# A change to a kernel

A Trainium2 kernel in Tile. Each change is traced through the code before it is run; then its result is given, and at the end why.

## The inputs

From the reference program:

~~~python
D_MODEL = 1024
BATCH = 1
SEQ = 1024
DEPTH = 2
CHUNK = 64
N_MIXERS = 2
N_S5 = (DEPTH + 1) // 2
N_GLA = DEPTH // 2
S5_GROUP = 16
S5_GROUPS = D_MODEL // S5_GROUP
S5_STATE = 64
DT_MIN = 1e-3
DT_MAX = 1e-1
GLA_HEADS = 4
GLA_QK = D_MODEL // 2
GLA_DK = GLA_QK // GLA_HEADS
GLA_DV = D_MODEL // GLA_HEADS
GLA_GATE_RANK = 16
GLA_GATE_TAU = 16.0
GLA_IN = 2 * GLA_QK + D_MODEL + GLA_GATE_RANK + D_MODEL
D_FF = 4 * D_MODEL
EPS = 1e-6
kernel_name = "chunk_causal_s5_gla_hybrid"
~~~

The reference program's inputs, by name, type and shape:

~~~text
x: float32 [1, 1024, 1024]
c: float32 [1, 1024]
w_ada: float32 [2, 1024, 6144]
b_ada: float32 [2, 6144]
norm_mix: float32 [2, 1024]
norm_mlp: float32 [2, 1024]
s5_a_re: float32 [1, 64, 64]
s5_a_im: float32 [1, 64, 64]
s5_log_dt: float32 [1, 64]
s5_b_re: float32 [1, 64, 64, 16]
s5_b_im: float32 [1, 64, 64, 16]
s5_c_re: float32 [1, 64, 16, 64]
s5_c_im: float32 [1, 64, 16, 64]
s5_d: float32 [1, 1024]
s5_w_glu: float32 [1, 1024, 2048]
gla_w_in: float32 [1, 1024, 3088]
gla_w_gate2: float32 [1, 16, 512]
gla_b_gate: float32 [1, 512]
gla_g_norm: float32 [1, 1024]
gla_w_out: float32 [1, 1024, 1024]
w_ff1: float32 [2, 1024, 4096]
w_ff2: float32 [2, 4096, 1024]
norm_final: float32 [1024]
~~~

## The kernel

This version passes the check below. Parts that the changes do not touch are left out, as marked.

~~~python
import math
from contextlib import ExitStack
import concourse.bass as bass
import concourse.tile as tile
from concourse import mybir
from concourse.masks import make_identity
from concourse._compat import with_exitstack
F32 = mybir.dt.float32
F32R = mybir.dt.float32r
I32 = mybir.dt.int32
AF = mybir.ActivationFunctionType
ALU = mybir.AluOpType
PSUM = bass.MemoryType.PSUM
DRAM = bass.MemoryType.DRAM
P = 128
L = 1024
D = 1024
KT = D // P
NT = L // P
FF = 4096
TAU = 8
WCOL = 1056
MAGIC = 12582912.0
EPS = 1e-6
PI = math.pi
TWO_PI = 6.283185
def _split12(v):
    m, e = math.frexp(v)
    return math.ldexp(round(math.ldexp(m, 12)), e - 12)
INV2PI = 1.0 / (2.0 * PI)
INV_A = _split12(INV2PI)
INV_B = _split12(INV2PI - INV_A)
INV_C = INV2PI - INV_A - INV_B
@with_exitstack
def trunk_kernel(ctx, tc, x, c, w_ada, b_ada, norm_mix, norm_mlp, s5_a_re, s5_a_im, s5_log_dt, s5_b_re, s5_b_im,
                 s5_c_re, s5_c_im, s5_d, s5_w_glu, gla_w_in, gla_w_gate2, gla_b_gate, gla_g_norm, gla_w_out,
                 w_ff1, w_ff2, norm_final, out, stop=None):
    nc = tc.nc
    V, S, G, T = nc.vector, nc.scalar, nc.gpsimd, nc.tensor
    cp = ctx.enter_context(tc.tile_pool(name="cp", bufs=1))
    dp = ctx.enter_context(tc.tile_pool(name="dp", bufs=1, space=DRAM))
    ps = ctx.enter_context(tc.tile_pool(name="ps", bufs=1, space=PSUM))
    wp = ctx.enter_context(tc.tile_pool(name="wp", bufs=1))
    def tt(out, a, b, op, e=None):
        (e or V).tensor_tensor(out=out, in0=a, in1=b, op=op)
    def stt(out, a, s, b, op0, op1):
        V.scalar_tensor_tensor(out=out, in0=a, scalar=s, in1=b, op0=op0, op1=op1)
    def ts(out, a, s1, op0, s2=None, op1=None, e=None):
        kw = {} if op1 is None else {"op1": op1}
        (e or V).tensor_scalar(out=out, in0=a, scalar1=s1, scalar2=s2, op0=op0, **kw)
    def act(out, a, f, **kw):
        S.activation(out=out, in_=a, func=f, **kw)
    def f32(ap):
        return ap.bitcast(F32)
    def bank(tag="mm"):
        return ps.tile([P, 512], F32, tag=tag, name=tag, bufs={"mm": 6, "tp": 2}[tag])
    def stg():
        return pools["st"].tile([P, WCOL], F32, tag="stg", name="stg", bufs=3)
    def stage(src, view=None):
        t = stg()[:, :1024]
        nc.sync.dma_start(out=t if view is None else view(t), in_=src)
        return t
    WSEQ = ["wa"] * 4 + ["mp"] * 5 + ["wa"] * 11 + (["wb"] + ["wa"] * 4) * 5 + ["wa"] * 3
    def wpair():
        pool = WSEQ.pop(0)
        nb = {"wa": 4, "mp": 5, "wb": 1}[pool]
        return [pools[pool].tile([P, WCOL], F32R, tag=t, name=t, bufs=nb) for t in ("wh", "wl")]
    def wsplit(src, view=None, n=1024):
        if src is None:
            s = stg()
            for v, p in view:
                nc.sync.dma_start(out=v(s[:, :n]), in_=p)
            view = None
        else:
            s = stage(src, view)
        h, l = wpair()
        split(h[:, :n], l[:, :n], s[:, :n])
        return (h, l) if view is None else (view(h[:, :n]), view(l[:, :n]))
    def split(h, l, s):
        act(h, s, AF.Copy)
        tt(l, s, f32(h), ALU.subtract)
    def wk():
        return wp.tile([P, 1024], F32, tag="wk", name="wk", bufs=3)
    def row(src, tag="row", bufs=3, pool="ww"):
        t = pools[pool].tile([P, 1024], F32, tag=tag, name="row", bufs=bufs)
        nc.sync.dma_start(out=t, in_=src.to_broadcast([P, 1024]))
        return t
    pools = {}
    def openp(name, side):
        pools[name] = tc.alloc_tile_pool(name=name, bufs=1, side=side, reuse_waits="tile")
        return pools[name]
    def close(*names):
        for n in names:
            pools[n].release()
    zp = openp("zp", "right")
    spb = openp("spb", "right")
    openp("st", "left")
    sp = openp("sp", "left")
    ident = cp.tile([P, P], F32, name="ident")
    make_identity(nc, ident)
    def const(v, name):
        t = cp.tile([P, 1], F32, name=name)
        G.memset(t, v)
        return t
    k_half = cp.tile([P, 8], F32, name="k_half")
    G.memset(k_half, -0.5)
    k_pi2 = const(PI / 2, "k_pi2")
    def rstd_of(ss, n, r=None):
        r = r if r is not None else wp.tile(list(ss.shape), F32, tag="rs", name="rs", bufs=4)
        ts(r, ss, 1.0 / n, ALU.mult, EPS, ALU.add)
        tt(r, r, k_half[:, :ss.shape[1]], ALU.pow, G)
        return r
    def rms(xt, junk):
        ss = wp.tile([P, 1], F32, tag="ss", name="ss", bufs=4)
        act(junk, xt, AF.Square, accum_out=ss)
        return rstd_of(ss, D)
    modr = [[dp.tile([1, D], F32, name=f"mod{i}_{j}") for j in range(6)] for i in range(2)]
    crow = sp.tile([KT, P], F32, name="crow")
# ... lines 119 to 121 left out
    csil = cp.tile([P, KT], F32, name="csil")
    act(csil, ct_ps[:, :KT], AF.Silu)
    csb = sp.tile([P, KT, 32], F32, name="csb")
    V.tensor_copy(out=csb, in_=csil.unsqueeze(2).to_broadcast([P, KT, 32]))
    ones = cp.tile([P, 32], F32, name="ones")
    G.memset(ones, 1.0)
    def ada_sum(l, j):
        acc = pools["ww"].tile([P, 1024], F32, tag="nrow", name="adacc", bufs=1)
        for kt in range(KT):
            w = stage(w_ada[l, kt * P:(kt + 1) * P, 1024 * j:1024 * (j + 1)])
            if kt == 0:
                ts(acc, w, csil[:, 0:1], ALU.mult)
            else:
                stt(acc, w, csil[:, kt:kt + 1], acc, ALU.mult, ALU.add)
        return acc
    def ada_row(l, j, acc):
        bt = wk()[:32, :]
        nc.sync.dma_start(out=bt, in_=b_ada[l:l + 1, 1024 * j:1024 * (j + 1)].to_broadcast([32, 1024]))
        for q in range(2):
            pst = bank()
            T.matmul(pst[:32, :], ones, acc[:, 512 * q:512 * (q + 1)], start=True, stop=True)
            tt(bt[:, 512 * q:512 * q + 512], pst[:32, :], bt[:, 512 * q:512 * q + 512], ALU.add)
        nc.sync.dma_start(out=modr[l][j], in_=bt[0:1, :])
    def gscale(i, j, norm):
        g = row(modr[i][j])
        n = row(norm, tag="nrow", bufs=1)
        stt(g, g, 1.0, n, ALU.add, ALU.mult)
        return g
    def norm_T(h, xt, g, sh, evac, order=(0, 1)):
        r = rms(xt, h)
        stt(h, xt, r, g, ALU.mult, ALU.mult)
        tt(h, h, sh, ALU.add, G)
        for q in order:
            pt = bank("tp")
            for k in range(4):
                T.transpose(pt[:, P * k:P * k + P], h[:, P * (4 * q + k):P * (4 * q + k + 1)], ident)
            evac(q, pt.rearrange("p (k t) -> p k t", k=4))
    def mm3(pst, ah, al, bh, bl, first, last, **kw):
        T.matmul(pst, ah, bh, start=first, stop=False, **kw)
        T.matmul(pst, ah, bl, start=False, stop=False, **kw)
        T.matmul(pst, al, bh, start=False, stop=last, **kw)
    x0 = x[0].rearrange("(c t) d -> c t d", t=TAU)
    def big():
        return wp.tile([P, NT, D], F32, tag="big", name="big", bufs=1)
    xb = big()
    NG2 = 32
    NB = 3
    NU = 3
    prow = sp.tile([96, P], F32, name="prow")
    nc.sync.dma_start(out=prow[0:32, :], in_=s5_a_re[0].rearrange("(q r) p -> q (r p)", r=2))
    nc.sync.dma_start(out=prow[32:64, :], in_=s5_a_im[0].rearrange("(q r) p -> q (r p)", r=2))
    ldt = sp.tile([96, 2], F32, name="ldt")
# ... lines 174 to 176 left out
    drow = sp.tile([8, P], F32, name="drow")
    nc.sync.dma_start(out=drow, in_=s5_d[0:1, :].rearrange("o (b d) -> (o b) d", d=P))
    Eb = [spb.tile([P, 2, 4, 2, P], F32, name=f"Eb{i}") for i in range(NB)]
# ... lines 180 to 187 left out
    arow = sp.tile([24, P], F32, name="arow")
# ... lines 189 to 191 left out
    for kt in range(KT):
        for t in ((0, 1) if kt == 0 else (kt + 1,) if kt + 1 < TAU else ()):
            nc.sync.dma_start(out=xb[:, 7 - t, :], in_=x0[:, t, :])
        for hf in range(2):
# ... lines 196 to 198 left out
            elif n < 12:
                w = zp.tile([P, 1024], F32, tag="pz", name="wada", bufs=9)
            elif n == 15:
                w = spb.tile([P, 2, 4, P], F32, tag="LBT", name="LBT", bufs=NB).rearrange("p i q k -> p (i q k)")
            else:
                w = spb.tile([P, 8, P], F32, tag="U", name="U", bufs=NU).rearrange("p g k -> p (g k)")
# ... lines 205 to 208 left out
    par = sp.tile([P, 3, NG2], F32, name="par")
    act(par, pt[:, :96].rearrange("p (a q) -> p a q", a=3), AF.Copy)
    ar, ai, ld = par[:, 0, :], par[:, 1, :], par[:, 2, :]
    BT = sp.tile([P, NG2, 2, 16], F32, name="BT")
    CT = sp.tile([P, NG2, 2, 16], F32, name="CT")
# ... lines 214 to 222 left out
    dexp = sp.tile([8, 2, 4, 32], F32, name="dexp")
    G.memset(dexp, 0.0)
    dcol = sp.tile([P, 2, 8], F32, name="dcol")
# ... lines 226 to 230 left out
    mask = sp.tile([P, 16], F32, name="mask")
    V.tensor_reduce(out=mask, in_=ident.rearrange("k (q x) -> k x q", q=4)[:, 0:16, :], op=ALU.add,
                    axis=mybir.AxisListType.X)
    kd = dp.tile([8, 32, 8, 240], F32, name="kd")
    Ksb = [sp.tile([P, 2, 240], F32, name=f"Ks{i}") for i in range(2)]
# ... lines 236 to 243 left out
    def small(shape, dt=F32):
        n_s[0] += 1
        return sp.tile(shape, dt, name=f"s{n_s[0]}")
    def rnd(a):
        k = small(list(a.shape))
        ts(k, a, MAGIC, ALU.add)
        ts(k, k, MAGIC, ALU.subtract)
        return k
# ... lines 252 to 282 left out
    m8 = spb.tile(sh1, F32, name="m8")
# ... lines 284 to 344 left out
    def tmp(tag="tmp"):
        return (spb if tag == "tmp" else sp).tile([P, 512], F32, tag=tag, name=tag, bufs=6 if tag == "tmp" else 3)
    def cmul(orr, oi, a_r, a_i, b_r, b_i, view, e=None, tag="tmp"):
        for o, p, q, op in ((orr, b_r, b_i, ALU.subtract), (oi, b_i, b_r, ALU.add)):
            t0, t1 = view(tmp(tag)), view(tmp(tag))
            tt(t0, a_r, p, ALU.mult, e)
            tt(t1, a_i, q, ALU.mult, e)
            tt(o, t0, t1, op, e)
# ... lines 353 to 358 left out
    Ln = small([P, 8, NG2])
    ts(Ln, Lr[:, 0:8, :], -1.0, ALU.mult)
    BB = sp.tile([P, NG2, 3, 16], F32, name="BB")
    fsh = [P, NG2, 16]
    def inputs():
        cmul(BB[:, :, 0, :], BB[:, :, 1, :],
             fr[:, 0, :].unsqueeze(2).to_broadcast(fsh), fr[:, 1, :].unsqueeze(2).to_broadcast(fsh),
             BT[:, :, 0, :], BT[:, :, 1, :], lambda t: t.rearrange("p (q h) -> p q h", h=16))
        act(BB[:, :, 2, :], BB[:, :, 0, :], AF.Copy)
    pt = bank("tp")
    T.transpose(pt[:, :24], arow, ident[:24, :24])
    acol = small([P, 24])
    act(acol, pt[:, :24], AF.Copy)
    mask8 = small([P, 8])
    V.tensor_reduce(out=mask8, in_=ident.rearrange("k (g h) -> k g h", g=8), op=ALU.add, axis=mybir.AxisListType.X)
    sel = small([P, 8, 16])
    V.tensor_reduce(out=sel[:, 0, :], in_=ident.rearrange("k (g h) -> k h g", g=8), op=ALU.add,
                    axis=mybir.AxisListType.X)
    V.tensor_copy(out=sel[:, 1:8, :], in_=sel[:, 0:1, :].to_broadcast([P, 7, 16]))
    cF = small([P, 16])
    cC = small([P, 8])
    for i in range(16):
        G.memset(cF[:, i:i + 1], 8.0 * i)
    for i in range(8):
        G.memset(cC[:, i:i + 1], 128.0 * i)
    def phases(cc, n):
        sh = [P, NG2, n]
        a = small(sh)
        ccb = cc.unsqueeze(1).to_broadcast(sh)
        tt(a, thi.unsqueeze(2).to_broadcast(sh), ccb, ALU.mult)
        k = tmp()[:, :NG2 * n].rearrange("p (q n) -> p q n", n=n)
        ts(k, a, MAGIC, ALU.add)
        ts(k, k, MAGIC, ALU.subtract)
        tt(a, a, k, ALU.subtract)
        tt(k, tlo.unsqueeze(2).to_broadcast(sh), ccb, ALU.mult)
        tt(a, a, k, ALU.add)
        return a
    ph_ = {}
    rot = {}
    def rotation(b):
        sh = [P, 4, 8, 16]
        rt = zp.tile([P, 2, 512], F32, tag="pz", name="rot", bufs=9)
        a = tmp()
        a4 = a.rearrange("p (q c f) -> p q c f", q=4, c=8)
        tt(a4, ph_[8][:, 4 * b:4 * b + 4, :].unsqueeze(3).to_broadcast(sh),
           ph_[16][:, 4 * b:4 * b + 4, :].unsqueeze(2).to_broadcast(sh), ALU.add)
        k = tmp()
        ts(k, a, MAGIC, ALU.add)
        ts(k, k, MAGIC, ALU.subtract)
        tt(a, a, k, ALU.subtract)
        yield
        act(rt[:, 1, :], a, AF.Sin, scale=TWO_PI)
        act(rt[:, 0, :], a, AF.Abs)
        act(rt[:, 0, :], rt[:, 0, :], AF.Sin, scale=-TWO_PI, bias=k_pi2)
        rot[b] = rt
    zt, UU, LT, TB, XX = {}, {}, {}, {}, {}
    def feed(b, tag="tp"):
        un = wk().rearrange("p (g k) -> p g k", g=8)
        tt(un.rearrange("c g (t h) -> c t g h", h=16),
           xb[:, :, P * b:P * b + P].rearrange("c t (g h) -> c t g h", h=16),
           rs.unsqueeze(2).unsqueeze(3).to_broadcast([P, 8, 8, 16]), ALU.mult, G)
        pts = []
        for g8 in range(8):
            if g8 % 4 == 0:
                pts.append(bank(tag))
            T.transpose(pts[-1][:, P * (g8 % 4):P * (g8 % 4) + P], un[:, g8, :], ident)
        yield
        U = spb.tile([P, 8, P], F32, tag="U", name="U", bufs=NU)
        for g8 in range(8):
            act(U[:, g8, :], pts[g8 // 4][:, P * (g8 % 4):P * (g8 % 4) + P], AF.Identity,
                scale=gs[:, 1, g8, b:b + 1], bias=gs[:, 0, g8, b:b + 1])
        UU[b] = U
    def run(steps):
        for _ in steps:
            pass
    v4 = lambda t: t.rearrange("p (q k h) -> p q k h", q=4, k=8)
    def tab_e(b):
        qs = slice(4 * b, 4 * b + 4)
        sh = [P, 4, 8, 16]
        E = stg()[:, :1024].rearrange("p (i q k) -> p i q k", i=2, q=4)
        Lq = [t[:, 0:8, qs].rearrange("p k q -> p q k").unsqueeze(3).to_broadcast(sh) for t in (Lr, Li, Ln)]
        Cq = [CT[:, qs, i, :].unsqueeze(2).to_broadcast(sh) for i in range(2)]
        t = [tmp() for _ in range(4)]
        for tx, a_, b_ in ((t[0], Cq[0], Lq[0]), (t[1], Cq[1], Lq[1]), (t[2], Cq[1], Lq[2]), (t[3], Cq[0], Lq[1])):
            tt(v4(tx), a_, b_, ALU.mult)
        Ef = E.rearrange("p i q k -> p i (q k)")
        yield
        tt(Ef[:, 0, :], t[0], t[1], ALU.subtract, G)
        tt(Ef[:, 1, :], t[2], t[3], ALU.subtract, G)
        yield
        eb = Eb[b % NB]
        for r in range(2):
            rr = slice(64 * r, 64 * r + 64)
            act(eb[rr, :, :, r, :], E[rr], AF.Copy)
    def tab_lb(b):
        qs = slice(4 * b, 4 * b + 4)
        sh = [P, 4, 8, 16]
        Rq = [t[:, 1:9, qs].rearrange("p k q -> p q k").unsqueeze(3).to_broadcast(sh) for t in (Lr, Li)]
        Bq = [BB[:, qs, i, :].unsqueeze(2).to_broadcast(sh) for i in range(2)]
        LB = stg()[:, :1024].rearrange("p (i q k) -> p i q k", i=2, q=4)
        LBf = LB.rearrange("p i q (k h) -> p i q k h", k=8)
        cmul(LBf[:, 0], LBf[:, 1], Bq[0], Bq[1], Rq[0], Rq[1], v4, G, 'tmpg')
        LBT = spb.tile([P, 2, 4, P], F32, tag="LBT", name="LBT", bufs=NB)
        for i in range(2):
            pt = bank("tp")
            for q in range(4):
                T.transpose(pt[:, P * q:P * q + P], LB[:, i, q, :], ident)
            act(LBT[:, i].rearrange("p q k -> p (q k)"), pt, AF.Copy)
        LT[b] = LBT
    def tab_k(b):
        q0 = 4 * b
        eb = Eb[b % NB]
        Kp = bank("tp")
        for q in range(4):
            for i in range(2):
                T.matmul(Kp[32 * q:32 * q + 32, 0:256], BB[:, q0 + q, i:i + 2, :].rearrange("p i h -> p (i h)"),
                         eb[:, i, q].rearrange("p r k -> p (r k)"), start=(i == 0), stop=(i == 1))
        Kv = Kp[:, 0:256].rearrange("p (r k) -> p r k", r=2)
        Ks = Ksb[b % 2][:, :, 112:240]
        act(Ks[:, :, 16:], Kv[:, :, 16:], AF.Copy)
        for r in range(2):
            stt(Ks[:, r, 0:16], mask, dcol[:, r, b:b + 1], Kv[:, r, 0:16], ALU.mult, ALU.add)
        for r in range(2):
            nc.sync.dma_start(out=kd[b].rearrange("x (q r) k -> r q x k", r=2)[r], in_=Ksb[b % 2][:, r, :])
        Tb = spb.tile([P, 8, P], F32, tag="Tb", name="Tb", bufs=NB)
        k0 = kd[b, 0:16, :, 0:P]
        nc.sync.dma_start(out=Tb, in_=bass.AP(k0.tensor, k0.offset, [[16, TAU]] + [list(v) for v in k0.ap]))
        TB[b] = Tb
    def states(b):
        U, LBT = UU[b], LT[b]
        qs = slice(4 * b, 4 * b + 4)
        Sp = [bank(), bank()]
        for q in range(4):
            for i in range(2):
                for r in range(2):
                    T.matmul(Sp[i][64 * r:64 * r + 64, P * q:P * q + P], LBT[:, i, q, 64 * r:64 * r + 64],
                             U[:, 2 * q + r, :], start=True, stop=True)
        cs_, sn_ = rot[b][:, 0, :], rot[b][:, 1, :]
        W = spb.tile([P, 2, 512], F32, tag="W", name="W", bufs=1)
        t = [tmp() for _ in range(4)]
        tt(t[0], Sp[0], cs_, ALU.mult)
        tt(t[1], Sp[1], sn_, ALU.mult)
        tt(t[2], Sp[1], cs_, ALU.mult)
        tt(t[3], Sp[0], sn_, ALU.mult)
        tt(W[:, 0, :], t[0], t[1], ALU.add)
        tt(W[:, 1, :], t[2], t[3], ALU.subtract)
        R8 = spb.tile([P, 4, P], F32, tag="R8", name="R8", bufs=1)
        act(R8, m8[:, qs].unsqueeze(2).to_broadcast([P, 4, P]), AF.Copy)
        G.memset(R8[:, :, 0:1], 0.0)
        for i in range(2):
            V.tensor_tensor_scan(out=W[:, i, :], data0=R8.rearrange("p q c -> p (q c)"), data1=W[:, i, :],
                                 initial=0.0, op0=ALU.mult, op1=ALU.add)
        X = spb.tile([P, 2, 4, P], F32, tag="X", name="X", bufs=2)
        G.memset(X[:, :, :, 0:1], 0.0)
        vc = lambda a: a.rearrange("p (q c) -> p q c", q=4)[:, :, 0:127]
        t = [tmp() for _ in range(4)]
        tt(t[0], W[:, 0, :], cs_, ALU.mult)
        tt(t[1], W[:, 1, :], sn_, ALU.mult)
        tt(t[2], W[:, 1, :], cs_, ALU.mult)
        tt(t[3], W[:, 0, :], sn_, ALU.mult)
        tt(X[:, 0, :, 1:], vc(t[0]), vc(t[1]), ALU.subtract)
        XX[b] = X
        return V.tensor_tensor(out=X[:, 1, :, 1:], in0=vc(t[2]), in1=vc(t[3]), op=ALU.add)
    def output(b):
        U, Tb, X, eb = UU[b], TB[b], XX[b], Eb[b % NB]
        Yp = [bank(), bank()]
        for q in range(4):
            y = Yp[q // 2][:, 256 * (q % 2):256 * (q % 2) + 256]
            for r in range(2):
                T.matmul(y[:, P * r:P * r + P], U[:, 2 * q + r, :], Tb[:, 2 * q + r, :],
                         start=(q % 2 == 0 and r == 0), stop=False)
        for q in range(4):
            y = Yp[q // 2][:, 256 * (q % 2):256 * (q % 2) + 256]
            for i in range(2):
                T.matmul(y, X[:, i, q, :], eb[:, i, q].rearrange("p r k -> p (r k)"), start=False,
                         stop=(q % 2 == 1 and i == 1))
        z = zp.tile([P, 8, P], F32, tag="pz", name="z", bufs=9)
        zv = z.rearrange("c t (m g h) -> c m g t h", m=2, h=16)
        for m in range(2):
            ins = S.activation(out=zv[:, m], in_=Yp[m].rearrange("c (g t h) -> c g t h", g=4, t=8),
                               func=AF.Gelu_apprx_tanh)
        zt[b] = z
        return ins
    ss = small([P, 8])
    def squares(ts_):
        for t in ts_:
            act(wk(), xb[:, t, :], AF.Square, accum_out=ss[:, t:t + 1])
    with tc.manual_schedule(engines={mybir.EngineType.DVE, mybir.EngineType.Activation, mybir.EngineType.Pool}):
        inputs()
        squares((7, 6))
        e0 = tab_e(0)
        next(e0)
        ph_[16] = phases(cF, 16)
        ph_[8] = phases(cC, 8)
        e1 = tab_e(1)
        next(e1)
        tab_lb(0)
        squares((5,))
        next(e0)
        next(e0, None)
        squares((4, 3))
        run(rotation(0))
        tab_lb(1)
        squares((2,))
        rs = small([P, 8])
        run(rotation(1))
        next(e1)
        r2 = rotation(2)
        next(r2)
        squares((1, 0))
        rstd_of(ss, D, rs)
        f0 = feed(0, "mm")
        next(f0)
        mrow = tmp()
        act(mrow, abk, AF.Copy)
        pt = bank("tp")
        for k in range(4):
            T.transpose(pt[:, P * k:P * k + P], mrow[:, P * k:P * k + P], ident)
        mc = small([P, 2, 8])
        tt(mc.rearrange("p j (i k) -> p (j i) k", k=4), pt.rearrange("p (k i x) -> p i k x", k=4, x=32)[:, :, :, 0],
           acol[:, 0:16].rearrange("p (i k) -> p i k", k=4), ALU.add)
        stt(mc[:, 1, :], mc[:, 1, :], 1.0, acol[:, 16:24], ALU.add, ALU.mult)
        mx = small([P, 2, 8, 8])
        tt(mx, mc.unsqueeze(2).to_broadcast([P, 2, 8, 8]),
           mask8.unsqueeze(1).unsqueeze(3).to_broadcast([P, 2, 8, 8]), ALU.mult)
        pt = bank("tp")
        T.matmul(pt[:, 0:128], sel.rearrange("p t h -> p (t h)"), mx.rearrange("p i g b -> p (i g b)"), start=True,
                 stop=True)
        gs = small([P, 2, 8, 8])
        act(gs.rearrange("p i g b -> p (i g b)"), pt[:, 0:128], AF.Copy)
        next(f0, None)
        next(e1, None)
        next(r2, None)
    tab_k(0)
    run(feed(1))
    tab_k(1)
    for b in range(3, 8):
        run(rotation(b))
    def glu_weights(j, k2s=range(4)):
        wg = []
        for k2 in k2s:
            src = s5_w_glu[0, 2 * k2 * P:(2 * k2 + 2) * P, :].rearrange("(k p) (v n) -> p k v n", p=P, v=2)
            h, l = wsplit(None, [(lambda a, k=k: a.rearrange("p (k v n) -> p k v n", k=2, v=2)[:, k],
                                  src[:, k, :, 256 * j:256 * j + 256]) for k in range(2)])
            wg += [(h[:, 512 * k:512 * k + 512], l[:, 512 * k:512 * k + 512]) for k in range(2)]
        return wg
    for b in range(8):
        last = states(b)
        if b > 0:
            output(b - 1)
        if b + 2 < 8:
            run(feed(b + 2))
            run(tab_e(b + 2))
            tab_lb(b + 2)
            tab_k(b + 2)
        if b == 5:
            sp.release()
            openp("wa", "left")
    with tc.issue_after(last.ins):
        wg = glu_weights(0, range(3))
    last = output(7)
    with tc.issue_after(last.ins):
        wg += glu_weights(0, (3,))
    if stop == "z":
        for b in range(8):
            nc.sync.dma_start(out=out[0].rearrange("(c t) d -> c t d", t=8)[:, :, P * b:P * b + P], in_=zt[b])
        spb.release()
        zp.release()
        for n in ("wa", "st"):
            pools[n].release()
        return
    spb.release()
    openp("ww", "left")
    openp("hp", "left")
    def hT():
        return [[pools["hp"].tile([P, 4, KT, P], F32R, tag="hT", name="hT", bufs=4) for _ in range(2)] for _ in range(2)]
    zT = hT()
    def ztrans(t):
        for q in range(2):
            pt = bank("tp")
            for k in range(4):
                T.transpose(pt[:, P * k:P * k + P], zt[4 * q + k][:, t, :], ident)
            split(zT[t // 4][0][:, t % 4, 4 * q:4 * q + 4, :], zT[t // 4][1][:, t % 4, 4 * q:4 * q + 4, :],
                   pt.rearrange("p (k t) -> p k t", k=4))
    def wset(src):
        w = []
        for k2 in range(4):
            w.append(wsplit(src[2 * k2 * P:(2 * k2 + 2) * P].rearrange("(k p) n -> p k n", p=P),
                            lambda a: a.rearrange("p (k n) -> p k n", k=2)))
        return [(w[kt // 2][0][:, kt % 2, :], w[kt // 2][1][:, kt % 2, :]) for kt in range(KT)]
    def tok_mm(pst, hT_, t, w, cs=slice(None)):
        hh, hl = (hT_[t // 4][i][:, t % 4] for i in range(2))
        for kt in range(KT):
            mm3(pst, hh[:, kt, :], hl[:, kt, :], w[kt][0][:, cs], w[kt][1][:, cs], kt == 0, kt == KT - 1)
    xs1 = dp.tile([L, D], F32, name="xs1")
    def put(hT_, t):
        def evac(q, src):
            ks = slice(4 * q, 4 * q + 4)
            split(hT_[t // 4][0][:, t % 4, ks, :], hT_[t // 4][1][:, t % 4, ks, :], src)
        return evac
    def first_half(side):
        br = openp("br", side)
        return [[br.tile([P, 4, 512], F32R, name=f"{n}{q + 1}1") for n in "hl"] for q in range(2)]
    def second_half(side):
        return openp("rw", side).tile([P, 2, 4, 512], F32, name="raw")
    def put_block(R, t, xv, g, sh):
        tk = slice(P * (t % 4), P * (t % 4) + P)
        def evac(q, src):
            if t < 4:
                split(R[q][0][:, :, tk], R[q][1][:, :, tk], src)
            elif q:
                act(R[2][:, 1, :, tk], src, AF.Copy)
            else:
                tt(R[2][:, 0, :, tk], src, R[2][:, 1, :, tk], ALU.subtract)
        norm_T(stg()[:, :1024], xv, g, sh, evac, (0, 1) if t < 4 else (1, 0))
    def put_natural(hT_, t):
        def evac(q, src):
            ks = slice(4 * q, 4 * q + 4)
            for hf in range(2):
                v = [hT_[hf][i].rearrange("p T k (c t) -> p t k T c", t=TAU)[:, t, ks] for i in range(2)]
                split(v[0], v[1], src[:, :, 64 * hf:64 * hf + 64].rearrange("p k (T c) -> p k T c", c=16))
        return evac
    ztrans(0)
    ztrans(1)
    held = [pools["ww"].tile([P, 1024], F32, tag="row", name="held", bufs=3) for _ in range(2)]
    def gated(t, js, u):
        tt(u, u, gt1[:, js], ALU.mult)
        xv = xb[:, 7 - t, js]
        tt(xv, xv, u, ALU.add)
    ADA = [(0, 2), (1, 0), (0, 3), (0, 4), (0, 5), (1, 1), (1, 2), (1, 3), (1, 4), (1, 5)]
    for j in range(4):
        if j > 0:
            wg = glu_weights(j)
        js = slice(256 * j, 256 * j + 256)
        for t in range(NT):
            pst = bank()
            tok_mm(pst, zT, t, wg)
            if j == 0:
                if t + 2 < NT:
                    ztrans(t + 2)
                sg = held[t // 4][:, 256 * (t % 4):256 * (t % 4) + 256]
            else:
                sg = pools["ww"].tile([P, 256], F32, tag="sg", name="sg", bufs=3)
            if j < 3 and t in (1, 5):
                acc = ada_sum(*ADA[0])
            if j < 3 and t in (3, 7):
                ada_row(*ADA.pop(0), acc)
            act(sg, pst[:, 256:], AF.Sigmoid)
            tt(sg, pst[:, 0:256], sg, ALU.mult)
            if j > 0:
                gated(t, js, sg)
            if j == 3:
                xv = xb[:, 7 - t, :]
                if stop == "xa0":
                    nc.sync.dma_start(out=out[0].rearrange("(c t) d -> c t d", t=TAU)[:, t, :], in_=xv)
                    continue
                put_block(R, t, xv, g2, sh2)
        if j == 0:
            zp.release()
            openp("mp", "right")
            gt1 = row(modr[0][2])
            for t in range(NT):
                gated(t, js, held[t // 4][:, 256 * (t % 4):256 * (t % 4) + 256])
        if j == 2:
            g2 = gscale(0, 4, norm_mlp[0:1, :])
            sh2 = row(modr[0][3])
            pools["mp"].release()
            R = first_half("right") + [second_half("right")]
    close("hp", "ww", "wa", "st")
    if stop == "xa0":
        close("rw", "br")
        return
    NFB = FF // (2 * P)
    def mlp(i, R, xt, lay, keep, turn, finish):
        op = {}
        for n, side, tags, pad in lay:
            openp(n, side)
            if pad:
                G.memset(pools[n].tile([P, pad], F32, name="pad"), 0.0)
            for tg in tags:
                op[tg] = pools[n].tile([P, 4, 512], F32R, name=tg) if tg != "gt2" else row(modr[i][5], "gt2", 1, n)
        gt2 = op["gt2"]
        B11, B21, r12, r22 = R[0], R[1], R[2][:, 0], R[2][:, 1]
        B22, T1, T2, T3 = ((op["h" + k], op["l" + k]) for k in ("22", "1", "2", "3"))
        def rot(tag, shape, n):
            return pools[tag].tile(shape, F32R, tag=tag, name=tag, bufs=n)
        def load_a(b):
            R01 = []
            for k in range(2):
                r = wk().rearrange("p (k i f) -> p k i f", k=4, i=2)
                nc.sync.dma_start(out=r.rearrange("p k i f -> p k (i f)"),
                                  in_=w_ff1[i].rearrange("(k p) f -> p k f", p=P)[:, 4 * k:4 * k + 4,
                                                                                 256 * b:256 * b + 256])
                R01.append(r)
            r0, r1 = R01
            s = wk().rearrange("p (k i f) -> p k i f", k=4, i=2)
            if b == 0:
                tt(s, r0, r1, ALU.add, G)
            else:
                tt(s[:, :, 0], r0[:, :, 1], r1[:, :, 1], ALU.add, G)
                tt(s[:, :, 1], s[:, :, 0], r0[:, :, 0], ALU.subtract, G)
                tt(r0[:, :, 1], r0[:, :, 1], r0[:, :, 0], ALU.subtract, G)
            parts = []
            for r, tag, n in ((r0, "pA", 4), (r1, "pA", 4), (s, "pS", 3)):
                h, l = (rot(tag, [P, 4, 2, P], n) for _ in range(2))
                split(h, l, r)
                parts += [(h[:, :, k], l[:, :, k]) for k in range(2)]
            if b > 0:
                tt(r1[:, :, 0], r1[:, :, 0], s[:, :, 1], ALU.subtract, G)
                d = rot("pS", [P, 2, 4, P], 3)
                split(d[:, 0], d[:, 1], r1[:, :, 0])
                parts.append((d[:, 0], d[:, 1]))
            return parts
        def load_w2(f):
            r = wk()
            nc.sync.dma_start(out=r, in_=w_ff2[i, P * f:P * f + P, :])
            tt(r, r, gt2, ALU.mult, G)
            h, l = (rot("w2", [P, 1024], 4) for _ in range(2))
            split(h, l, r)
            return h, l
        def prod(pst, a, b, first, last):
            for k in range(4):
                mm3(pst, a[0][:, k], a[1][:, k], b[0][:, k, :], b[1][:, k, :], first and k == 0, last and k == 3,
                    skip_group_check=True)
        def activate(a2, c, sq):
            if c is sq:
                stt(sq, c, 0.0, c, ALU.max, ALU.mult)
            else:
                act(sq, c, AF.Relu)
                stt(sq, c, 0.0, sq, ALU.max, ALU.mult)
            split(a2[:, :512], a2[:, 512:], sq)
        A = load_a(0)
        for t in range(4):
            tk = slice(P * t, P * t + P)
            for (h, l), r in ((B22, r22), (T3, r12)):
                split(h[:, :, tk], l[:, :, tk], r[:, :, tk])
        def sums():
            halves = [(slice(None), slice(2 * k, 2 * k + 2)) for k in range(2)]
            for s in halves:
                tt(r12[s], f32(B11[0])[s], r12[s], ALU.subtract)
# ... lines 799 to 804 left out
            T4 = [pt.tile([P, 4, 512], F32R, name=n) for n in ("h4", "l4")]
# ... lines 806 to 812 left out
        for b in range(NFB):
# ... lines 814 to 856 left out
            else:
                A = load_a(b + 1)
# ... lines 859 to 875 left out
    def qweights(f):
        src = gla_w_in[0].rearrange("(k p) f -> p k f", p=P)[:, :, P * f:P * f + P]
        view = lambda a: a.rearrange("p (k f) -> p k f", k=KT)
        if f == 3:
            wq.append(wsplit(src, view))
            return
        h, l = (v[:, :1024] for v in wpair())
        r = wk()
        nc.sync.dma_start(out=view(r), in_=src)
        split(h, l, r)
        wq.append((view(h), view(l)))
    def turn0():
        close("pt", "br")
        for n in ("hp", "ww", "wa"):
            openp(n, "right")
        hG.append(hT())
        rows1["g"] = gscale(1, 1, norm_mix[1:2, :])
        rows1["s"] = row(modr[1][0])
        openp("nk", "right")
    def fin0(t, xv):
        if stop == "xb0":
            nc.sync.dma_start(out=out[0].rearrange("(c t) d -> c t d", t=TAU)[:, t, :], in_=xv)
            return
        nc.sync.dma_start(out=xs1.rearrange("(c t) d -> c t d", t=TAU)[:, t, :], in_=xv)
        norm_T(pools["nk"].tile([P, 1024], F32, tag="nk", name="nk", bufs=4), xv, rows1["g"], rows1["s"], put_natural(hG[0], t))
        if 1 <= t < 4:
            qweights(t - 1)
# ... lines 903 to 914 left out
    NH = 4
    qT = mp.tile([P, NH, L], F32, name="qT")
# ... lines 917 to 924 left out
    mir = mp.tile([P, P + 2], F32R, name="mir")
    act(mir, mi[:, :P + 2], AF.Copy)
    m1, ind = mir[:, :P], mir[:, P:P + 2]
    w2a = mp.tile([17, 512], F32, name="w2a")
    nc.sync.dma_start(out=w2a[0:16, :], in_=gla_w_gate2[0])
    nc.sync.dma_start(out=w2a[16:17, :], in_=gla_b_gate[0:1, :])
    w_in = gla_w_in[0]
    def queries(f, hf, th=None):
        w = wq[f]
        n = 512 if th is None else 256
        pst = bank()
        for kt in range(KT):
            hv = [hG[hf][i][:, :, kt, :] for i in range(2)]
            qo = qT[:, f, 512 * hf:512 * hf + 512]
            if th is not None:
                hv = [v.rearrange("p T (c t) -> p T c t", t=TAU)[:, :, :, 4 * th:4 * th + 4] for v in hv]
                qo = qo.rearrange("p (c t) -> p c t", t=TAU)[:, :, 4 * th:4 * th + 4]
            mm3(pst[:, :n], w[0][:, kt, :], w[1][:, kt, :], hv[0], hv[1], kt == 0, kt == KT - 1)
        act(qo, pst[:, :n] if th is None else pst[:, :n].rearrange("p (c t) -> p c t", t=4), AF.Copy,
            scale=float(P) ** -0.5)
    for th in range(2):
# ... lines 946 to 960 left out
    for k2 in range(4):
        parts = []
        for j in range(2):
            for o, n, c0 in ((0, 256, 512 + 256 * j), (256, 8, 2048 + 8 * j)):
                parts.append((lambda a, o=o, n=n, j=j: a.rearrange("p (k m) -> p k m", k=2)[:, :, 264 * j + o:264 * j + o + n],
                              w_in[2 * k2 * P:2 * k2 * P + 2 * P, c0:c0 + n].rearrange("(k p) n -> p k n", p=P)))
        h, l = wsplit(None, parts, 1056)
        wkk += [(h[:, 528 * k:528 * k + 528], l[:, 528 * k:528 * k + 528]) for k in range(2)]
    qweights(3)
    gn = row(gla_g_norm[0:1, :])
    kz = [mp.tile([P, 2, 512], F32, name=f"kz{i}") for i in range(2)]
    for i in range(2):
        G.memset(kz[i], 0.0)
    kcs = pools["ww"].tile([P, 1024], F32, tag="nrow", name="kcs", bufs=1)
    gls, gTs, e1s, decs = {}, {}, {}, {}
    def keys(t, j):
        if j == 0:
            gls[t] = mp.tile([P, 16], F32, tag="gl", name="gl", bufs=2)
        pst = bank()
        tok_mm(pst[:, 0:264], hG, t, wkk, slice(264 * j, 264 * j + 264))
        act(gls[t][:, 8 * j:8 * j + 8], pst[:, 256:264], AF.Copy)
        act(kcs[:, 512 * (t % 2) + 256 * j:512 * (t % 2) + 256 * j + 256], pst[:, 0:256], AF.Copy)
    def ranks(t):
        pt = bank("tp")
        T.transpose(pt[:16, :P], gls.pop(t), ident)
        gT = gTs[t] = mp.tile([17, P], F32, tag="gT", name="gT", bufs=2)
        G.memset(gT, 1.0)
        act(gT[0:16, :], pt[:16, :P], AF.Copy)
    def gate(t):
        zp_ = bank("tp")
        T.matmul(zp_, gTs.pop(t), w2a, start=True, stop=True)
        e1 = wk()[:, :512]
        act(e1, zp_, AF.Abs)
        act(e1, e1, AF.Exp, scale=-1.0)
        act(e1, e1, AF.Ln, bias=1.0)
        stt(e1, zp_, 0.0, e1, ALU.min, ALU.subtract)
        er = e1s[t] = pools["ww"].tile([P, 2, 512], F32R, tag="row", name="er", bufs=3)
        split(er[:, 0], er[:, 1], e1)
    def decay(t):
        er = e1s.pop(t)
# ... lines 1001 to 1009 left out
        dec = decs[t] = mp.tile([P, NH, 2], F32, tag="dec", name="dec", bufs=3)
        act(dec, ge[:, 0:8].rearrange("p (h c) -> p h c", h=NH), AF.Exp, scale=1.0 / 16.0)
        for c2 in range(2):
            cr = slice(64 * c2, 64 * c2 + 64)
            tt(kz[t % 2][cr, c2, :], kcs[cr, 512 * (t % 2):512 * (t % 2) + 512], ek[cr, :], ALU.mult)
    Ss = [None]
    def states(t):
        dec = decs.pop(t)
        Sc = []
        for c2 in range(2):
            S_new = mp.tile([P, NH, 256], F32, tag="S", name="S", bufs=2)
            for hp2 in range(2):
# ... lines 1022 to 1026 left out
                for hh in range(2):
                    h = 2 * hp2 + hh
                    if Ss[0] is None:
                        act(S_new[:, h, :], kvp[:, 256 * hh:256 * hh + 256], AF.Copy)
                    else:
# ... lines 1032 to 1036 left out
    def attend(t, Sc):
# ... lines 1038 to 1043 left out
        ssq = wp.tile([P, NH], F32, tag="ss4", name="ss4", bufs=2)
        for h in range(NH):
            o_h = op[h // 2][:, 256 * (h % 2):256 * (h % 2) + 256]
            act(pools["ww"].tile([P, 256], F32, tag="sg", name="sg", bufs=3), o_h, AF.Square, accum_out=ssq[:, h:h + 1])
# ... lines 1048 to 1053 left out
    def outgate(j, t):
        if t == 0:
            wr[j] = wset(w_in[:, 2064 + 512 * j:2576 + 512 * j])
        js = slice(512 * j, 512 * j + 512)
        pst = bank()
        tok_mm(pst, hG, t, wr[j])
        sr = wk()[:, :512]
        act(sr, pst, AF.Silu)
        tt(vo[:, t, js], vo[:, t, js], sr, ALU.mult)
# ... lines 1063 to 1098 left out
    R = first_half("left")
# ... lines 1100 to 1133 left out
    def turn1():
        rowf["n"] = row(norm_final.unsqueeze(0), "gt2", 1, "g")
    def fin1(t, xv):
        o = wk()
        r = rms(xv, o)
        stt(o, xv, r, rowf["n"], ALU.mult, ALU.mult)
        nc.sync.dma_start(out=out[0, P * t:P * t + P, :], in_=o)
# ... lines 1141 to 1143 left out
_INS = ['x', 'c', 'w_ada', 'b_ada', 'norm_mix', 'norm_mlp', 's5_a_re', 's5_a_im', 's5_log_dt', 's5_b_re', 's5_b_im',
        's5_c_re', 's5_c_im', 's5_d', 's5_w_glu', 'gla_w_in', 'gla_w_gate2', 'gla_b_gate', 'gla_g_norm', 'gla_w_out',
        'w_ff1', 'w_ff2', 'norm_final']
_OUTS = [((1, 1024, 1024), 'float32')]
def kernel(**inputs):
# ... lines 1149 to 1155 left out
    for name in _INS:
# ... lines 1157 to 1160 left out
        args.append(nc.dram_tensor(f"in_{name}_dram", a.shape, _mybir.dt.from_np(a.dtype), kind="ExternalInput").ap())
    for i, (shape, dtype) in enumerate(_OUTS):
        dt = _mybir.dt.from_np(_np.dtype(dtype))
        args.append(nc.dram_tensor(f"out_{i}_dram", shape, dt, kind="ExternalOutput").ap())
# ... lines 1165 to 1170 left out
~~~

## The check

Each version is built for the chip and then run in the instruction-level simulator with its race detector on. The run must end, and the outputs must be finite and agree with the reference within bounds. A version can fail by a data race, a semaphore race, a deadlock, NaN or inf, wrong values, a read of memory that it has not written, or a refusal by the build. The simulator fills memory that was never written with NaN and refuses most reads of bytes that still belong to an earlier tile. Tile gives a tile its slot at its first write; tiles of one tag take their slots in the order in which the code first writes them, while other ready work may be reordered; a deadlock over slots is found when the kernel is built. The race detector takes semaphore waits and drains, with what follows from them, as order. Queue order serves between TensorE's matmuls and transposes, except in the row-tile case below; on another engine it does not order a compute instruction's write after an earlier compute instruction's read, whatever the distance. It also counts as data races, when nothing orders them, two engines on one PSUM bank and 32-partition quadrant, reads included; two matmuls from different row tiles of one tiling mode into one bank and quadrant; and two Pool instructions in which different Q7 cores both read or both write the same 16 partitions, the cores being counted from each operand's start partition. A wait on an engine's compute instruction covers its earlier compute instructions. Most reads of SBUF or PSUM bytes last written under another tensor's name are refused, padding included.

## Change 1, to the kernel above

~~~diff
--- before.py
+++ after.py
@@ -556,24 +556,29 @@
         squares((5,))
         next(e0)
         next(e0, None)
-        squares((4, 3))
+        squares((4,))
+        tab_k(0)
+        squares((3,))
         run(rotation(0))
-        tab_lb(1)
+        next(e1)
         squares((2,))
+        run(rotation(1))
+        squares((1, 0))
         rs = small([P, 8])
-        run(rotation(1))
-        next(e1)
-        r2 = rotation(2)
-        next(r2)
-        squares((1, 0))
         rstd_of(ss, D, rs)
+        next(e1, None)
         f0 = feed(0, "mm")
         next(f0)
+        tab_lb(1)
+        run(rotation(2))
+        run(rotation(3))
         mrow = tmp()
         act(mrow, abk, AF.Copy)
         pt = bank("tp")
         for k in range(4):
             T.transpose(pt[:, P * k:P * k + P], mrow[:, P * k:P * k + P], ident)
+        r4 = rotation(4)
+        next(r4)
         mc = small([P, 2, 8])
         tt(mc.rearrange("p j (i k) -> p (j i) k", k=4), pt.rearrange("p (k i x) -> p i k x", k=4, x=32)[:, :, :, 0],
            acol[:, 0:16].rearrange("p (i k) -> p i k", k=4), ALU.add)
@@ -585,15 +590,15 @@
         T.matmul(pt[:, 0:128], sel.rearrange("p t h -> p (t h)"), mx.rearrange("p i g b -> p (i g b)"), start=True,
                  stop=True)
         gs = small([P, 2, 8, 8])
+        next(r4, None)
         act(gs.rearrange("p i g b -> p (i g b)"), pt[:, 0:128], AF.Copy)
         next(f0, None)
-        next(e1, None)
-        next(r2, None)
-    tab_k(0)
-    run(feed(1))
-    tab_k(1)
-    for b in range(3, 8):
-        run(rotation(b))
+        f1 = feed(1, "mm")
+        next(f1)
+        tab_k(1)
+        for b in (5, 6, 7):
+            run(rotation(b))
+        next(f1, None)
     def glu_weights(j, k2s=range(4)):
         wg = []
         for k2 in k2s:
~~~

### Trace

1. Hunks in order.
   - (a) `squares((4, 3))` is split, with `tab_k(0)` between. It touches one "tp" bank, Ksb[0], kd[0] and Tb.
   - (b) `tab_lb(1)` moves below `feed(0, "mm")`. E1's Pool subtractions now precede rotation(1), and E1's copy into Eb[1] follows `rstd_of`.
   - (c) rotations 2 and 3 run whole before mrow. They use "tmp" and "pz".
   - (d) `r4` brackets mc, mx and gs.
   - (e) feed(1) takes "mm" instead of "tp". It, tab_k(1) and rotations 5 to 7 join the manual block.

2. Python names first. `rotation` has one yield and `feed` has one; `tab_e` has two. e0 gets three `next` calls, the last guarded. e1 gets the opening one, `next(e1)`, then `next(e1, None)`: also three, so both subtractions and the Eb[1] copies are emitted. r4, f0 and f1 each get two. Rotations 0, 1, 2, 3, 4 and 5–7 give eight entries of `rot`. `rs` is bound before feed(0) starts; `gs` is bound before the second half of f0 or f1. Nothing is unbound.

3. Is every column of ss written before the pow? The squares are (7,6), (5), (4), (3), (2), (1,0): eight columns. `rstd_of(ss, D, rs)` follows (1,0). The Vector `ts` reads ss after ScalarE accumulates it, and Tile emits that dependency from the recorded accesses.

4. Inputs of the early tab_k(0). The matmuls read `BB[:, q0 + q, i:i + 2, :]`; planes 0 and 1 come from cmul in `inputs()`, and plane 2 from its `act`. eb = Eb[0] gets its diagonal blocks in the third step of e0, just above. The other blocks of Eb, and columns 0:112 of Ksb, are prepared (if at all) in left-out lines above the block, which the diff does not touch. mask is printed above; dcol is filled in left-out lines also above. No read now comes ahead of its writer.

5. PSUM in tab_k. For each q the output is partitions 32q..32q+31 of one bank, K=128, so these are column tiles of one row tile. `start=(i == 0)` clears one bank × quadrant. The Trainium skill's page "PSUM — Partial Sum Buffer" makes the zero region the bank times the written quadrants, so q=1 does not clear q=0's bits. ScalarE reads columns 16: and VectorE reads columns 0:16 of the same bank. These are two engines on one bank, a collision if unordered, but Tile serializes a same-bank pair of two engines within one tensor. Moving the call does not remove that edge.

6. Manual queues, printed order, for cycles.
   - Vector: inputs, e0 mults, phases, e1 mults, tab_k(0) stt, rot0, rot1, rstd ts, rot2, rot3, r4 arithmetic, mc, mx, tab_k(1) stt, rot5–7.
   - ScalarE: BB copy, sq7, sq6, LBT0, sq5, Eb0, sq4, Ks0, sq3, rot0, sq2, rot1, sq1, sq0, Eb1, LBT1, rot2, rot3, mrow, rot4, gs, U0, Ks1, rot5–7, U1.
   - Pool: LB0, E0, E1, pow, un0, LB1, un1.

7. "tmp", six slots. Inputs use four, which Vector frees itself. e0 holds four and the phases use one at a time. e1 wants four more, eight in all: does Vector stick? E0's subtractions are on Pool behind only LB0, whose inputs are BB, Lr and Li; none waits on e1's mults. They free four, leaving e1's four. rot0 takes a and k, making six. In rot1, a1 reuses k0's slot, and k1 needs either a0 freed by ScalarE or E1's subtractions. E1's are next on Pool and for their inputs wait only on the e1 mults, already issued by Vector. So rot1 proceeds.

8. After that, rot2 and rot3 each hold an `a` until ScalarE's Sin and Abs. ScalarE first needs Eb1 (Pool E1) and LBT1 (Pool LB1, then PE). Pool reaches LB1 after pow and un0; pow needs Vector's rstd ts, which stands before rot2. Once E1's subtractions are done, live at worst are a2, k2, a3, k3, no more than four. Then mrow is first written by ScalarE, before r4's a in tag order. Does mrow wait on anything in Vector behind r4? It waits on rot2, rot3, LBT1 and abk, all fed by earlier Vector work. r4 then takes two slots with at most a2, a3 and mrow live: five.

9. r4's second half stands before gs on ScalarE. It needs Vector's r4 arithmetic, which stands before mc. U0 needs gs and the transposes of un0. No edge points back.

10. "stg", three slots. First writes go LB0, E0, E1, LB1. LB1 needs one of the first three freed: LB0 goes by PE transposes, E0 by the Eb0 copies. Both stand well before LBT1. Earlier weight tiles in this tag are released by PE work whose exact lines are left out, and that work's place is unchanged.

11. "tp", two banks. First writes: LBT0 twice, Kp0, LBT1 twice, mrow's pt, the sel product, Kp1. Each is read by ScalarE or Vector in that same sequence. Even if abk, whose allocation is not shown, held one of the two until mrow, the remaining bank could turn over: each user's reader precedes the next user's reader, and mrow's read waits for none behind it.

12. "mm", six banks. feed(0) holds two until U0 and feed(1) two until U1. With abk there too, that makes five; states(0) may wait for one, released by mrow or U0, neither of which waits on states. "wk" has three slots: squares' junk frees at once on ScalarE, and un0 and un1 are freed by the transposes. The "U" order stays U0, U1.

13. "pz", nine slots: weight tiles n=3 to n=11, then eight rots, then z. rot3 and rot4 are written earlier than before and may wait for a weight's matmul, which waits on DMA and csb only. Order 0..7 is kept, so z0 may use the ninth slot and z1 needs rot0 freed after states(0). `output(0)` comes after states(1), so that is satisfied. "LBT": the n=15 tile plus LBT0 and LBT1 fill three.

14. Memory order. kd[1] is written by two DMAs and then read into Tb. The skill's "DMA: Bandwidth & Descriptors" says two DMAs are not ordered by their queue, so a completion wait is needed; kd is a Tile DRAM tile, and the write/read dependency is tracked wherever the call stands. Ksb[0] is rewritten first in tab_k(2), still after the DMAs of tab_k(0), and that write-after-read edge is tracked too. Added Pool operations all start at partition 0, so their core mapping agrees.

15. Values and space. Operands and formulas are unchanged, no new tile shape appears, and the count of `small` calls is the same. feed(1)'s bank tag alters only placement.

16. Weighing. The riskiest accesses are rot1's k slot and tab_k(0)'s early read of Eb[0]. The first is closed by `next(e1)` standing ahead of `rstd_of` on Pool; the second by `next(e0, None)` above `tab_k(0)`. No fault was found in the printed lines, so the forecast is a pass, with a little doubt left for the hidden abk and weight-tile lines.

Verdict before the run: it passes the check (chance of passing: 88 in 100).

### Result

The version passed the check.

## Why change 1 passed

A near version deadlocked:

~~~text
DeadlockException: Deadlock detected!
Tile X_1075 (needed by I-1076, InstMemset from kernel.py::512) is waiting for a slot of tag 'X' (without tag= or offset=, a tile's tag is its name) of pool 'spb' (bufs=2); all of that tag's slots are held by X_814, X_934.
Tile R8_929 (needed by I-930, InstActivation from kernel.py::52) is waiting for a slot of tag 'R8' (without tag= or offset=, a tile's tag is its name) of pool 'spb' (bufs=1); all of that tag's slots are held by R8_809.
[cut]
~~~

From that version to this one:

~~~diff
--- before.py
+++ after.py
@@ -594,5 +594,5 @@
         act(gs.rearrange("p i g b -> p (i g b)"), pt[:, 0:128], AF.Copy)
         next(f0, None)
-        f1 = feed(1)
+        f1 = feed(1, "mm")
         next(f1)
         tab_k(1)
~~~

The easiest place to break is the manual block's end. `f1 = feed(1, "mm")` fills two PSUM tiles, and `next(f1)` stops before their ScalarE readers, the U1 activations. `tab_k(1)` then takes `Kp = bank("tp")`, and `next(f1, None)` emits U1 only after it and rotations 5 to 7. "tp" has two banks, "mm" six. With "mm", Kp only needs the bank of an earlier "tp" user, whose reader stands ahead on its queue.

The near version differs only in `feed(1)`, whose default tag is "tp". Its two tiles hold both "tp" banks until U1. The activation into Ks for b=1 stands before U1 on ScalarE, whose order is fixed by `manual_schedule`, and needs Kp, which needs one of those banks: a cycle. Vector's manual order likewise stops at the `stt` into Ks; the "tmp" tiles of rotations 5 to 7 are written behind it, and those of `states` come after them in tag order, so the scans of `states` never run. The printed message names only R8 (one slot) and X (two slots), held by earlier tiles. These are likely the downstream part, and the cut text may hold the "tp" line. The deciding rule is that a tile keeps its slot until its last reader. The code gives the tag counts and the order, and the message confirms that tiles wait for slots.

The trace in hindsight. The forecast was right. Steps 6, 11 and 12 carry it: U1 after Ks1 on ScalarE, no feed tile among the "tp" users, feed(1)'s two banks in "mm".

Step 15 is false: "feed(1)'s bank tag alters only placement". The tag decides whether Kp finds a bank; with "tp" the two feed tiles fill both, and the near version deadlocks.

Step 16 ranked rot1's slot and Eb[0] as riskiest and did not weigh the feed tag, so the central hazard was avoided by listing, not tested. Steps 4, 10, 11 and 12 leaned on left-out lines (Eb and Ksb preparation, weight work, abk). The pass settles those doubts for the checker; a chip run is not run.

To carry over. When a generator is left suspended inside a manually ordered block with PSUM tiles still unread, count the banks of its tag against every tile of that tag taken before it resumes, and check whether the readers wait behind those tiles on the same queue.
